# A change to a kernel

A Trainium2 kernel in Tile. Each change is traced through the code before it is run; then its result is given, and at the end why.

## The inputs

From the reference program:

~~~python
D_MODEL = 1024
BATCH = 1
SEQ = 1024
DEPTH = 2
HEAD_DIM = 64
NSA_HEADS = 4
NSA_KV_HEADS = 1
CMP_LEN = 32
CMP_STRIDE = 16
CMP_HIDDEN = 128
SEL_BLOCK = 64
SEL_TOP = 16
NSA_WINDOW = 512
MLA_HEADS = 4
MLA_Q_RANK = 256
MLA_KV_RANK = 128
MLA_NOPE = 64
MLA_ROPE = 32
MLA_V = 64
ROPE_THETA = 10000.0
SWA_HEADS = 8
SWA_KV_HEADS = 1
SWA_WINDOW = 128
REL_BUCKETS = 32
REL_MAX_DIST = 512
N_BIAS_HEADS = NSA_HEADS + SWA_HEADS
Q_BLOCK = 128
NORM_EPS = 1e-6
NEG = -1e30
BIG = 1e9
W_A = NSA_HEADS * HEAD_DIM
W_B = MLA_HEADS * MLA_V
W_C = SWA_HEADS * HEAD_DIM
D_MIX = W_A + W_B + W_C
A_Q = NSA_HEADS * HEAD_DIM
A_KV = 6 * NSA_KV_HEADS * HEAD_DIM
A_GATE = 3 * NSA_HEADS
B_CQ = MLA_Q_RANK
B_CKV = MLA_KV_RANK
B_KR = MLA_ROPE
C_Q = SWA_HEADS * HEAD_DIM
C_KV = 2 * SWA_KV_HEADS * HEAD_DIM
IN_SIZES = (A_Q, A_KV, A_GATE, B_CQ, B_CKV, B_KR, C_Q, C_KV, D_MIX)
D_IN = A_Q + A_KV + A_GATE + B_CQ + B_CKV + B_KR + C_Q + C_KV + D_MIX
_drawn_inputs = setup_inputs
def setup_inputs(seed: int = 0) -> dict:
    key = jax.random.key(seed)
    ks = jax.random.split(key, 14)
    f32 = jnp.float32
    def nrm(k, shape, scale):
        return jax.random.normal(k, shape, f32) * scale
    return {
        'x': nrm(ks[0], (BATCH, SEQ, D_MODEL), 1.0),
        'w_in': nrm(ks[1], (DEPTH, D_MODEL, D_IN), D_MODEL ** -0.5),
        'w_out': nrm(ks[2], (DEPTH, D_MIX, D_MODEL), D_MIX ** -0.5),
        'norm_pre': 1.0 + nrm(ks[3], (DEPTH, D_MODEL), 0.05),
        'norm_post': 1.0 + nrm(ks[4], (DEPTH, D_MODEL), 0.05),
        'cmp_pos': nrm(ks[5], (DEPTH, 2, CMP_LEN, HEAD_DIM), 0.1),
        'cmp_w1': nrm(ks[6], (DEPTH, 2, CMP_LEN * HEAD_DIM, CMP_HIDDEN), (CMP_LEN * HEAD_DIM) ** -0.5),
        'cmp_w2': nrm(ks[7], (DEPTH, 2, CMP_HIDDEN, HEAD_DIM), CMP_HIDDEN ** -0.5),
        'mla_q_norm': 1.0 + nrm(ks[8], (DEPTH, MLA_Q_RANK), 0.05),
        'mla_w_uq': nrm(ks[9], (DEPTH, MLA_Q_RANK, MLA_HEADS * (MLA_NOPE + MLA_ROPE)), MLA_Q_RANK ** -0.5),
        'mla_kv_norm': 1.0 + nrm(ks[10], (DEPTH, MLA_KV_RANK), 0.05),
        'mla_w_ukv': nrm(ks[11], (DEPTH, MLA_KV_RANK, MLA_HEADS * (MLA_NOPE + MLA_V)), MLA_KV_RANK ** -0.5),
        'swa_sinks': nrm(ks[12], (DEPTH, SWA_HEADS), 0.5),
        'rel_bias': nrm(ks[13], (N_BIAS_HEADS, REL_BUCKETS), 0.5),
    }
def setup_inputs(seed=0):
    import zlib
    import numpy as np
    out = dict(_drawn_inputs(seed))
    spreads = {}
    factors = {'mla_q_norm': 3.186, 'swa_sinks': 7.5}
    for name, (base, spread) in spreads.items():
        noise = np.random.default_rng([zlib.crc32(name.encode()), seed]).standard_normal(out[name].shape)
        drawn = base * np.exp(spread * noise) if base else spread * noise
        out[name] = __import__('jax').numpy.asarray(drawn.astype(out[name].dtype))
    for name, factor in factors.items():
        out[name] = (out[name] * factor).astype(out[name].dtype)
    return out
~~~

## The kernel

This version passes the check below.

~~~python
import math
from contextlib import ExitStack
import numpy as np
import concourse.bass as bass
import concourse.tile as tile
from concourse import mybir
from concourse._compat import with_exitstack
from concourse.masks import make_identity
F16 = mybir.dt.float16
F32 = mybir.dt.float32
AF = mybir.ActivationFunctionType
OP = mybir.AluOpType
T = 1024
D = 1024
DEPTH = 2
NT = T // 128
KT = D // 128
EPS = 1e-6
SW = 256.0
SQ = 16.0
SP = 256.0
SM = 16.0
SEVAC = SQ / SW
ALPHA = 0.125 / (SQ * SQ)
ALPHA_B = 96.0 ** -0.5 / (SQ * SQ)
OSCALE = 1.0 / (SP * SQ)
NC_CMP = T // 16 - 1
MASKED = -1e30 / ALPHA
L_A = 1151
L_W = 255
L_C = 383
L_M = 126
O_A = 0
O_W = O_A + L_A
O_C = O_W + L_W
O_M = O_C + L_C
L_ALL = O_M + 16 * L_M
def t5_bucket(dist):
    dist = np.maximum(dist, 0)
    large = 16 + (np.log(np.maximum(dist, 1).astype(np.float32) / np.float32(16))
                  / np.float32(math.log(512 / 16)) * np.float32(16)).astype(np.int32)
    return np.where(dist < 16, dist, np.minimum(large, 31))
def bucket_rows():
    d_a = 1023 - np.arange(L_A)
    d_w = 639 - np.arange(L_W)
    d_c = 255 - np.arange(L_C)
    b, m = np.meshgrid(np.arange(16), np.arange(L_M), indexing="ij")
    d_m = (16 * (63 - m) + b - 31).reshape(-1)
    rows = np.zeros((33, L_ALL), np.float32)
    col = 0
    for d, ok in ((d_a, d_a >= 0), (d_w, d_w < 512), (d_c, (d_c >= 0) & (d_c < 128)), (d_m, d_m >= 0)):
        r = np.where(ok, t5_bucket(d), 32)
        rows[r, col + np.arange(d.size)] = 1.0
        col += d.size
    return rows
def rope_rows():
    half = 16
    inv = np.float32(10000.0) ** (-np.arange(half, dtype=np.float32) / np.float32(half))
    ang = (np.arange(T, dtype=np.float32)[:, None] * inv[None, :]).astype(np.float32)
    c = np.cos(ang.astype(np.float64)).astype(np.float32).T * np.float32(SEVAC)
    s = np.sin(ang.astype(np.float64)).astype(np.float32).T * np.float32(SEVAC)
    r = np.stack([np.tile(np.concatenate([c, c]), (4, 1)), np.tile(np.concatenate([-s, s]), (4, 1))], axis=1)
    return r.reshape(128, 2, 2, 512).transpose(2, 0, 1, 3)
def causal_strip():
    p = np.arange(128)[:, None]
    c = np.arange(128)[None, :]
    return np.where(p - c >= 0, 0.0, -1e30 / ALPHA_B).astype(np.float32)
def row_mask():
    return (np.arange(128) >= 31).astype(np.float32).reshape(128, 1)
@with_exitstack
def trunk(ctx, tc, a, out):
    nc = tc.nc
    pool = ctx.enter_context(tc.tile_pool(name="sb", bufs=1))
    psum = ctx.enter_context(tc.tile_pool(name="ps", bufs=1, space=bass.MemoryType.PSUM))
    uid = [0]
    def sb(shape, dtype, tag, bufs=1):
        uid[0] += 1
        return pool.tile(shape, dtype, tag=tag, name=f"{tag}_{uid[0]}", bufs=bufs)
    def view(base, off, shape, dtype):
        size = math.prod(shape[1:])
        v = base[:shape[0], off:off + (size if dtype == F32 else size // 2)]
        if dtype != F32:
            v = v.bitcast(dtype)
        if len(shape) > 2:
            names = "abcd"[:len(shape) - 1]
            v = v.rearrange(f"p ({' '.join(names)}) -> p {' '.join(names)}", **dict(zip(names, shape[1:])))
        return v
    BUFS = {"S": 3, "T": 2, "O": 1, "J": 2}
    def ps(tag):
        uid[0] += 1
        return psum.tile([128, 512], F32, tag=tag, name=f"ps{tag}_{uid[0]}", bufs=BUFS[tag])
    def split(src, scale, hi, lo):
        nc.scalar.activation(hi, src, AF.Copy, scale=scale)
        nc.vector.scalar_tensor_tensor(lo, src, scale, hi, op0=OP.mult, op1=OP.subtract)
    def dma(o, i):
        nc.sync.dma_start(o, i)
    class Ring:
        def __init__(self, base, off, size, slot=1):
            self.base, self.off, self.size, self.slot, self.at, self.live = base, off, size, slot, 0, []
        def take(self, shape, dtype):
            n = math.prod(shape[1:])
            n = n if dtype == F32 else n // 2
            if self.at + n > self.size:
                self.at = 0
            assert all(b <= self.at or a >= self.at + n for a, b in self.live)
            self.live.append((self.at, self.at + n))
            at = self.off + self.at
            self.at += -(-n // self.slot) * self.slot
            return view(self.base, at, shape, dtype)
        def done(self):
            self.live.pop(0)
    arena = sb([128, 7168], F32, "arena")
    HL = ((0, 0), (0, 1), (1, 0))
    ident = sb([128, 128], F32, "ident")
    make_identity(nc, ident)
    half_neg = sb([128, 8], F32, "halfneg")
    nc.vector.memset(half_neg, -0.5)
    cstrip = sb([128, 128], F32, "cstrip")
    rmask = sb([128, 1], F32, "rmask")
    zero = sb([128, 1], F32, "zero")
    nc.vector.memset(zero, 0.0)
    rows_d = nc.dram_tensor("bias_rows", (12, L_ALL), F32, kind="Internal").ap()
    rep_a = nc.dram_tensor("bias_rows_a", (4, 128, O_C), F32, kind="Internal").ap()
    rep_c = nc.dram_tensor("bias_rows_c", (8, 128, L_C), F32, kind="Internal").ap()
    z_d = nc.dram_tensor("gate_rows", (T, D), F32, kind="Internal").ap()
    x1_d = nc.dram_tensor("x_mid", (T, D), F32, kind="Internal").ap()
    def turn_by_dma(o, i):
        nc.sync.dma_start_transpose(o, i)
    def rstd_of(dst, ss, scale, n):
        nc.vector.tensor_scalar(dst, ss, scale, EPS, op0=OP.mult, op1=OP.add)
        nc.gpsimd.tensor_tensor(dst, dst, half_neg[:, :n], op=OP.pow)
    def row_bc(src, l, n):
        return bass.AP(tensor=src.tensor, offset=src.offset + l * n, ap=[[0, 128], [1, n]])
    def rows_ap(h, off, ap):
        return bass.AP(tensor=rows_d.tensor, offset=rows_d.offset + h * L_ALL + off, ap=ap)
    def strip_ap(r, h, off, n):
        pitch = r.shape[2]
        return bass.AP(tensor=r.tensor, offset=r.offset + h * 128 * pitch + off + 127, ap=[[pitch - 1, 128], [1, n]])
    plan = []
    for l in range(DEPTH):
        plan += [(l, g, h) for g in (10, 0, 12, 13, 1, 11, 4, 5, 3, 2, 6, 7, 8, 9, 20, 21, 22, 23) for h in range(2)]
    loaded = {}
    pending = list(plan)
    SIZE = {10: 8 * 204, 11: 1536}
    def load_next():
        if not pending:
            return
        l, g, h = pending.pop(0)
        n = SIZE.get(g, 2048) // 2
        ws = sb([128, T], F32, "ringS", 3)
        if g < 10:
            src = a["w_in"][l, g]
        elif g == 10:
            src = a["w_v"][l]
        elif g == 11:
            src = a["w_up"][l]
        elif g < 20:
            src = a["cmp_w1"][l, g - 12]
        else:
            src = a["w_out"][l, :, (g - 20) * 2048:(g - 19) * 2048]
        dma(ws[:, :n], src[:, h * n:(h + 1) * n])
        loaded[l, g, h] = ws
    def split_half(l, g, h, hi, lo):
        n = SIZE.get(g, 2048) // 2
        ws = loaded.pop((l, g, h))
        split(ws[:, :n], SW, hi[:, h * n:(h + 1) * n], lo[:, h * n:(h + 1) * n])
    def split_into(l, g, hi, lo):
        for h in range(2):
            split_half(l, g, h, hi, lo)
            load_next()
    def bias_setup():
        relT = sb([33, 12], F32, "relT")
        nc.vector.memset(relT[32:33, :], MASKED)
        dma(relT[:32, :], a["relT"])
        nc.vector.tensor_scalar(relT[:32, :], relT[:32, :], 1.0 / ALPHA, None, op0=OP.mult)
        for c0 in range(0, L_ALL, 1024):
            n = min(1024, L_ALL - c0)
            oh = arena[:33, 2048 + c0 % 2048:2048 + c0 % 2048 + T]
            dma(oh[:, :n], a["buckets"][:, c0:c0 + n])
            rw = arena[:12, 4096 + c0 % 2048:4096 + c0 % 2048 + T]
            for s in range(0, n, 512):
                m = min(512, n - s)
                p = ps("S")
                nc.tensor.matmul(p[:12, :m], relT, oh[:, s:s + m], start=True, stop=True)
                nc.scalar.activation(rw[:, s:s + m], p[:12, :m], AF.Copy)
            dma(rows_d[:, c0:c0 + n], rw[:, :n])
        for h in range(4):
            dma(rep_a[h], rows_ap(h, 0, [[0, 128], [1, O_C]]))
        for h in range(8):
            dma(rep_c[h], rows_ap(4 + h, O_C, [[0, 128], [1, L_C]]))
    def normed(hT, xt, xn, gpre, t, hl=None):
        ss = sb([128, 1], F32, "ss", 3)
        nc.scalar.activation(xn, xt, AF.Square, accum_out=ss)
        rs = sb([128, 1], F32, "rs", 3)
        rstd_of(rs, ss, 1.0 / D, 1)
        nc.vector.scalar_tensor_tensor(xn, xt, rs, gpre, op0=OP.mult, op1=OP.mult)
        if hl is not None:
            split(xn, 1.0, hl[:, 0], hl[:, 1])
            for i in range(2):
                turn_by_dma(hT[:, i, :, t * 128:(t + 1) * 128], hl[:, i])
            return
        for h in range(2):
            p = ps("T")
            for k in range(4):
                c = (4 * h + k) * 128
                nc.tensor.transpose(p[:, k * 128:(k + 1) * 128], xn[:, c:c + 128], ident)
            split(p.rearrange("p (k t) -> p k t", k=4), 1.0, hT[:, 0, 4 * h:4 * h + 4, t * 128:(t + 1) * 128],
                  hT[:, 1, 4 * h:4 * h + 4, t * 128:(t + 1) * 128])
    def first_norm(hT):
        r = sb([128, 4128], F32, "R16")
        gpre = view(arena, 0, [128, D], F32)
        for t in range(NT):
            xt = view(r, 1024 * (t % 4), [128, D], F32)
            dma(xt, a["x"][t * 128:(t + 1) * 128, :])
            if t == 0:
                dma(gpre, row_bc(a["norm_pre"], 0, D))
            if t in (1, 2, 3):
                load_next()
            normed(hT, xt, sb([128, D], F32, ("x", "tmp")[t % 2]), gpre, t)
    class Layer:
        pass
    def project(L, wh, sub, c, p):
        w = wh.rearrange("p s (k c) -> p s k c", k=KT)
        for k in range(KT):
            for i, (x, y) in enumerate(HL):
                nc.tensor.matmul(p, w[:, x, k, sub * 128:(sub + 1) * 128], L.hT[:, y, k, c * 512:(c + 1) * 512],
                                 start=(k == 0 and i == 0), stop=(k == KT - 1 and i == 2))
    def by_token(L, wh, width, t, p):
        w = wh.rearrange("p s (k c) -> p s k c", k=KT)
        for k in range(KT):
            for i, (x, y) in enumerate(((0, 0), (1, 0), (0, 1))):
                nc.tensor.matmul(p, L.hT[:, y, k, t * 128:(t + 1) * 128], w[:, x, k, :width],
                                 start=(k == 0 and i == 0), stop=(k == KT - 1 and i == 2))
    def split_w(l, g, base=None):
        n = SIZE.get(g, 2048)
        wh = view(sb([128, 2048], F32, "W", 2) if base is None else base, 0, [128, 2, n], F16)
        split_into(l, g, wh[:, 0], wh[:, 1])
        return wh
    def parts_of(L, p, scale=SEVAC):
        L.ntmp += 1
        t = view(L.sz, 512 * (L.ntmp % 2), [128, 2, 512], F16)
        split(p, scale, t[:, 0], t[:, 1])
        return t
    def all_parts(L, p, c):
        if c == 0:
            L.npair += 1
            L.pair = view(L.sz if L.npair % 2 else sb([128, D], F32, "x"), 0, [128, 2, T], F16)
        cs = slice(c * 512, (c + 1) * 512)
        split(p, SEVAC, L.pair[:, 0, cs], L.pair[:, 1, cs])
        return L.pair if c else None
    def stack(L, p, dst, h, c):
        t = all_parts(L, p, c)
        if t is not None:
            dma(dst[0:64, h], t[:64, 0])
            dma(dst[64:128, h], t[:64, 1])
            dma(dst[64:128, h + 1], t[64:, 0])
            dma(dst[0:64, h + 1], t[64:, 1])
    def rope_table(c):
        t = view(sb([128, D], F32, "x"), 0, [128, 2, 512], F32)
        dma(t, a["rope"][c])
        return t
    def turned(u, us, v, vs, table):
        t = view(sb([128, D], F32, "tmp"), 0, [128, 2, 512], F32)[us]
        nc.vector.tensor_tensor(t[:, 0], u[us], table[us, 0], op=OP.mult)
        nc.vector.tensor_tensor(t[:, 1], v[vs], table[vs, 1], op=OP.mult)
        nc.vector.tensor_tensor(t[:, 0], t[:, 0], t[:, 1], op=OP.add)
        return t[:, 0]
    def latent_tile(L, p, n, xn):
        ss = sb([128, 1], F32, "ss", 3)
        nc.scalar.activation(xn, p, AF.Square, scale=1.0 / SW, accum_out=ss)
        rs = sb([128, 1], F32, "rs", 3)
        rstd_of(rs, ss, 1.0 / n, 1)
        nc.vector.tensor_scalar(xn, p, rs, 1.0 / SW, op0=OP.mult, op1=OP.mult)
    def gained(ps_, g, hi, lo):
        nc.scalar.activation(hi, ps_, AF.Copy, scale=g)
        nc.vector.scalar_tensor_tensor(lo, ps_, g, hi, op0=OP.mult, op1=OP.subtract)
    def compress(L, l, w0):
        xs = [view(L.r, 1040 * s, [128, 2, 16, 65], F16) for s in range(2)]
        pe = sb([128, 2, 16], F32, "pe")
        dma(pe, a["cmp_pos"][l])
        for s in range(2):
            split(pe[:, s], SQ, xs[s][:, 0, :, 64], xs[s][:, 1, :, 64])
        for c in range(2):
            p = ps("J")
            project(L, w0, 1, c, p)
            for s in range(2):
                v = p[64 * s:64 * s + 64].rearrange("p (c j o) -> p o j c", j=8, o=2)
                for o in range(2):
                    dst = xs[s][64 * o:64 * o + 64, :, :8, 32 * c:32 * c + 32]
                    split(v[:, o], SEVAC, dst[:, 0], dst[:, 1])
        return xs
    def compress_hidden(L, l, xs):
        hid = L.hid = sb([128, 2, 64], F32, "hid")
        nc.vector.memset(hid, 0.0)
        hb = sb([128, 2], F32, "hb")
        w2 = L.w2 = sb([128, 192], F32, "w2")
        dma(w2, a["cmp_w2"][l])
        for s in range(2):
            nc.vector.tensor_copy(xs[s][:, :, 8:, 0:64], xs[s][:, :, :8, 1:65])
            w1 = split_w(l, 12 + s, arena[:, 2048 * (s + 1):2048 * (s + 2)])
            p = ps("J")
            for j in range(16):
                for i, (x, y) in enumerate(HL):
                    nc.tensor.matmul(p[:, :65], w1[:, x, j * 128:(j + 1) * 128], xs[s][:, y, j, :],
                                     start=(j == 0 and i == 0), stop=(j == 15 and i == 2))
            nc.vector.tensor_scalar(hb[:, s:s + 1], p[:, 64:65], 1.0 / (SW * SQ), None, op0=OP.mult)
            nc.scalar.activation(hid[:, s, :NC_CMP], p[:, :NC_CMP], AF.Silu, bias=hb[:, s:s + 1], scale=1.0 / (SW * SQ))
    def compressed(L):
        hid, w2 = L.hid, L.w2
        L.KM = sb([128, 2, 64], F16, "KM")
        L.VM = sb([128, 2, 2, 64], F16, "VM")
        nc.vector.memset(L.VM, 0.0)
        p = ps("T")
        nc.tensor.matmul(p[:, :64], w2[:, :128], hid[:, 0], start=True, stop=True)
        split(p[:, :64], SQ, L.KM[:, 0], L.KM[:, 1])
        for half in range(2):
            nc.tensor.matmul(p[64 * half:64 * half + 64, 128:192], hid[:, 1], w2[:, 128:], start=True, stop=True)
        for half in range(2):
            r = slice(64 * half, 64 * half + 64)
            split(p[r, 128:192], SQ, L.VM[r, half, 0], L.VM[r, half, 1])
    def first(L, l, wv):
        L.ntmp = L.npair = 0
        L.sz = sb([128, D], F32, "sz", 2)
        r = L.r = sb([128, 4128], F32, "R16")
        L.ckv = view(r, 0, [128, 2, T], F16)
        L.nrm = view(r, 1024, [128, 2, 2, 512], F16)
        L.up = view(r, 2080, [128, 2, 1536], F16)
        L.xn = [view(r, 3616 + 256 * i, [128, 256], F32) for i in range(2)]
        L.V = sb([128, 2, NT, 192], F16, "V")
        L.G = sb([128, NT, 12], F32, "G")
        for t in range(NT):
            p = ps("J")
            by_token(L, wv, 204, t, p[:, :204])
            split(p[:, :192], SEVAC, L.V[:, 0, t], L.V[:, 1, t])
            nc.vector.tensor_copy(L.G[:, t], p[:, 192:204])
        w0 = split_w(l, 0)
        xs = compress(L, l, w0)
        L.KA = sb([128, 2, 2, T], F16, "KA")
        for c in range(2):
            cs = slice(c * 512, (c + 1) * 512)
            p = ps("J")
            project(L, w0, 0, c, p)
            t = all_parts(L, p, c)
        for w in range(2):
            for half in range(2):
                dma(L.KA[half * 64:half * 64 + 64, w], t[w * 64:w * 64 + 64])
        compress_hidden(L, l, xs)
        nc.scalar.activation(L.G, L.G, AF.Sigmoid, scale=1.0 / SW)
        for h in range(4):
            nc.vector.tensor_mul(L.G[:, 0, 3 * h:3 * h + 1], L.G[:, 0, 3 * h:3 * h + 1], rmask)
        L.stC = view(arena, 0, [128, 8, 256], F32)
        for h in range(8):
            dma(L.stC[:, h], strip_ap(rep_c, h, 0, 256))
        L.nsink = sb([128, 8], F32, "nsink")
        dma(L.nsink, row_bc(a["sinks"], l, 8))
        nc.vector.tensor_scalar(L.nsink, L.nsink, -1.0, None, op0=OP.mult)
        L.gcols = sb([128, 3], F32, "gcols")
        dma(L.gcols, a["lat_norm"][l])
        L.w1 = split_w(l, 1)
        L.KC = sb([128, 2, T], F16, "KC")
        L.KB = sb([96, 4, 2, T], F16, "KB")
        for c in range(2):
            cs = slice(c * 512, (c + 1) * 512)
            table = rope_table(c)
            p = ps("J")
            project(L, L.w1, 0, c, p)
            split(p[:64], SEVAC, L.KC[:64, 0, cs], L.KC[:64, 1, cs])
            v = turned(p, slice(64, 96), p, slice(96, 128), table)
            split(v, 1.0, L.KB[64:96, 0, 0, cs], L.KB[64:96, 0, 1, cs])
        dma(L.KC[64:], L.KC[:64])
        for h in range(1, 4):
            dma(L.KB[64:96, h], L.KB[64:96, 0])
        split_into(l, 11, L.up[:, 0], L.up[:, 1])
        w4 = split_w(l, 4)
        L.QC = sb([128, 8, T], F16, "QC")
        for s in range(2):
            for c in range(2):
                p = ps("J")
                project(L, w4, s, c, p)
                stack(L, p, L.QC, 2 * s, c)
            if s == 0:
                compressed(L)
    def second(L, l):
        up = L.up
        w1 = L.w1.rearrange("p s (k c) -> p s k c", k=KT)[:, :, :, 128:]
        for c in range(2):
            pt = ps("T")
            for t in range(4):
                p = ps("J")
                tok = slice((4 * c + t) * 128, (4 * c + t + 1) * 128)
                for k in range(KT):
                    for i, (x, y) in enumerate(((0, 0), (1, 0), (0, 1))):
                        nc.tensor.matmul(p[:, :128], L.hT[:, y, k, tok], w1[:, x, k],
                                         start=(k == 0 and i == 0), stop=(k == KT - 1 and i == 2))
                xn = L.xn[t % 2][:, :128]
                latent_tile(L, p[:, :128], 128, xn)
                nc.tensor.transpose(pt[:, t * 128:(t + 1) * 128], xn, ident)
                yield 1.4
            cs = slice(c * 512, (c + 1) * 512)
            gained(pt, L.gcols[:, 2:3], L.ckv[:, 0, cs], L.ckv[:, 1, cs])
        w5 = split_w(l, 5)
        for s in range(2):
            for c in range(2):
                p = ps("J")
                project(L, w5, s, c, p)
                stack(L, p, L.QC, 4 + 2 * s, c)
                yield 5.2
        for i in range(2):
            for c in range(2):
                cs = slice(c * 512, (c + 1) * 512)
                p = ps("J")
                for k, (x, y) in enumerate(HL):
                    nc.tensor.matmul(p, up[:, x, 1024 + i * 128:1024 + (i + 1) * 128], L.ckv[:, y, cs],
                                     start=(k == 0), stop=(k == 2))
                t = all_parts(L, p, c)
                yield 0.7
            for w in range(2):
                dma(L.KB[:64, 2 * i + w], t[w * 64:w * 64 + 64])
        L.VB = sb([128, 2, NT, 256], F16, "VB")
        for t in range(NT):
            p = ps("J")
            for k, (x, y) in enumerate(HL):
                nc.tensor.matmul(p[:, :256], L.ckv[:, y, t * 128:(t + 1) * 128], up[:, x, 1280:1536],
                                 start=(k == 0), stop=(k == 2))
            split(p[:, :256], SEVAC, L.VB[:, 0, t], L.VB[:, 1, t])
            yield 0.4
        w3 = split_w(l, 3)
        L.QB = sb([96, 4, 2, T], F16, "QB")
        nrm = L.nrm
        for c in range(2):
            cs = slice(c * 512, (c + 1) * 512)
            for t in range(4):
                p = ps("J")
                by_token(L, w3, 256, 4 * c + t, p[:, :256])
                latent_tile(L, p[:, :256], 256, L.xn[t % 2])
                pt = ps("T")
                for k in range(2):
                    nc.tensor.transpose(pt[:, k * 128:(k + 1) * 128], L.xn[t % 2][:, k * 128:(k + 1) * 128], ident)
                for k in range(2):
                    gained(pt[:, k * 128:(k + 1) * 128], L.gcols[:, k:k + 1],
                           nrm[:, 0, k, t * 128:(t + 1) * 128], nrm[:, 1, k, t * 128:(t + 1) * 128])
                yield 2.8
            def group(g):
                p = ps("J")
                for k in range(2):
                    for i, (x, y) in enumerate(HL):
                        nc.tensor.matmul(p, up[:, x, k * 512 + g * 128:k * 512 + (g + 1) * 128], nrm[:, y, k],
                                         start=(k == 0 and i == 0), stop=(k == 1 and i == 2))
                return p
            for g in range(2):
                t = parts_of(L, group(g))
                for w in range(2):
                    dma(L.QB[:64, 2 * g + w, :, cs], t[w * 64:w * 64 + 64])
                yield 1.3
            table = rope_table(c)
            t = parts_of(L, turned(group(2), slice(0, 128), group(3), slice(0, 128), table), 1.0)
            for h in range(4):
                dma(L.QB[64:96, h, :, cs], t[32 * h:32 * h + 32])
            yield 2.6
        w2 = split_w(l, 2)
        L.QA = sb([128, 4, T], F16, "QA")
        for s in range(2):
            for c in range(2):
                p = ps("J")
                project(L, w2, s, c, p)
                stack(L, p, L.QA, 2 * s, c)
                yield 5.2
    def gate_path(L, l):
        zs = sb([128, D], F32, "sz", 2)
        w = split_w(l, 6)
        for g in range(6, 10):
            nxt = split_w(l, g + 1) if g < 9 else None
            for t in range(NT if g < 9 else 2):
                gate_columns(L, w, g, t, zs)
                yield 2.6
            w, L.wz = nxt, w
        L.zs = zs
    def gate_columns(L, w, g, t, zs):
        q = t // 2
        zt = view(zs, q % 2 * 512, [128, 2, 256], F32)
        p = ps("J")
        by_token(L, w, 256, t, p[:, :256])
        nc.scalar.activation(zt[:, t % 2], p[:, :256], AF.Copy, scale=1.0 / SW)
        if t % 2:
            dma(z_d[q * 256:(q + 1) * 256, (g - 6) * 256:(g - 5) * 256].rearrange("(t p) c -> p t c", p=128), zt)
    def ttr(o, i0, i1, alpha, init, acc):
        nc.vector.tensor_tensor_reduce(o, i0, i1, -alpha, init, OP.add, OP.min, acc)
    def expo(b, mx, sm):
        nc.scalar.activation(b, b, AF.Exp, bias=mx, scale=-1.0, accum_out=sm)
    BIGF = 3.0e38
    def own(q, h, n, qt):
        return q[:, h:h + n, qt * 128:(qt + 1) * 128].bitcast(F32)
    class Unit:
        def __init__(self, L, kind, qt, h, group, last, rings):
            self.rings = rings
            self.by_dma = len(rings) > 2 and qt >= BY_DMA[kind]
            self.L, self.kind, self.qt, self.h, self.group, self.last = L, kind, qt, h, group, last
            nk = 128 * (qt + 1)
            self.weight = {"slc": nk, "win": min(nk, 640), "cmp": 200, "swa": min(2 * nk, 512), "mla": nk}[kind] + 200
        def score(u):
            L, qt, kind, g = u.L, u.qt, u.kind, u.group
            if "mx" not in g:
                g["mx"] = sb([128, 8], F32, "mx", 4)
                g["sm"] = sb([128, 6], F32, "sm", 4)
            mx, sm = g["mx"], g["sm"]
            qs = slice(qt * 128, (qt + 1) * 128)
            u.pv = []
            if kind == "cmp":
                if "cm" not in g["tile"]:
                    cm = g["tile"]["cm"] = view(L.r, 3072 + 256 * (qt % 2), [128, 4, 64], F32)
                    for i in range(8):
                        dma(cm[i * 16:(i + 1) * 16, :, :NC_CMP],
                            rows_ap(0, O_M + 63 - 8 * qt - i, [[L_M, 16], [L_ALL, 4], [1, NC_CMP]]))
                cm = g["tile"]["cm"]
                b = u.b = u.rings[0].take([128, 128], F32)
                p = ps("S")
                for j in range(2):
                    h = u.h + j
                    r = slice(j * 64, j * 64 + 64)
                    for s in range(2):
                        nc.tensor.matmul(p[:, r], L.QA[:, h, qs], L.KM[:, s], start=(s == 0), stop=(s == 1))
                    ttr(b[:, r], p[:, r], cm[:, h], ALPHA, BIGF, mx[:, 3 * j:3 * j + 1])
                    expo(b[:, r], mx[:, 3 * j:3 * j + 1], sm[:, 3 * j:3 * j + 1])
                    u.pv.append((0, 3 * j, L.VM[:, j]))
                return
            if kind == "swa":
                k0 = max(0, qt - 1)
                nk = 128 * (qt + 1 - k0)
                p = ps("S")
                b = u.b = u.rings[0].take([128, 2 * nk], F32)
                for j in range(2):
                    h = u.h + j
                    col = h % 4
                    r = slice(j * nk, j * nk + nk)
                    for s in range(2):
                        nc.tensor.matmul(p[:, r], L.QC[:, h, qs], L.KC[:, s, k0 * 128:k0 * 128 + nk],
                                         start=(s == 0), stop=(s == 1))
                    ttr(b[:, r], p[:, r], L.stC[:, h, 256 - nk:], ALPHA, L.nsink[:, h:h + 1], mx[:, col:col + 1])
                    expo(b[:, r], mx[:, col:col + 1], sm[:, col:col + 1])
                    for i in range(nk // 128):
                        u.pv.append((len(u.pv), col, L.V[:, :, k0 + i, 128:192]))
                return
            h = u.h
            runs = [(max(0, qt - 3), qt + 1)]
            if qt > 3:
                runs.append((0 if kind != "win" else qt - 4, qt - 3))
            if kind == "mla":
                alpha, col, mid = ALPHA_B, h, 4 + h
                pairs = [(L.QB[:, h, x, qs], L.KB[:, h, y]) for x, y in HL]
            else:
                w = 0 if kind == "slc" else 1
                alpha, col, mid = ALPHA, 3 * (h % 2) + 1 + w, 6 + h % 2
                pairs = [(L.QA[:, h, qs], L.KA[:, w, s]) for s in range(2)]
            todo = []
            c = 0
            b = u.b = u.rings[0].take([128, sum(128 * (k1 - k0) for k0, k1 in runs)], F32)
            for k0, k1 in runs:
                n = 128 * (k1 - k0)
                p = ps("S")
                for i, (q, k) in enumerate(pairs):
                    nc.tensor.matmul(p[:, :n], q, k[:, k0 * 128:k1 * 128], start=(i == 0), stop=(i == len(pairs) - 1))
                if kind == "mla":
                    f = n if k1 <= qt else n - 128
                    cut = [(0, f, zero.to_broadcast([128, f]))] * (f > 0)
                    cut += [(f, 128, cstrip)] * (f < n)
                elif k1 > qt:
                    cut = [(0, n, L.stA[:, h, 768 - n:])]
                elif kind == "win":
                    cut = [(0, 128, L.stA[:, h, :128])]
                else:
                    f = n - 128
                    cut = [(0, f, L.stA[:, h, 128:129].to_broadcast([128, f]))] * (f > 0)
                    cut += [(f, 128, L.stA[:, h, 128:256])]
                for o, m, strip in cut:
                    todo.append((c + o, m, p[:, o:o + m], strip))
                for k in range(k0, k1):
                    v = L.VB[:, :, k, h * 64:(h + 1) * 64] if kind == "mla" else L.V[:, :, k, w * 64:(w + 1) * 64]
                    u.pv.append((len(u.pv), col, v))
                c += n
            init = BIGF
            for i, (o, m, src, strip) in enumerate(todo):
                acc = mx[:, col:col + 1] if i == len(todo) - 1 else mx[:, mid:mid + 1]
                ttr(b[:, o:o + m], src, strip, alpha, init, acc)
                init = acc
            expo(b[:, :c], mx[:, col:col + 1], sm[:, col:col + 1])
        def turn(u):
            n = u.b.shape[1] // 128
            u.pt = u.rings[1].take([128, 2, n, 128], F16)
            if u.by_dma:
                hl = view(u.rings[2](u), 0, [128, 2, 128 * n], F16)
                split(u.b, SP, hl[:, 0], hl[:, 1])
                turn_by_dma(u.pt.rearrange("p s k q -> p (s k) q"), hl.rearrange("p s k -> p (s k)"))
                u.rings[0].done()
                return
            for g in range(0, n, 4):
                m = min(4, n - g)
                p = ps("T")
                for i in range(m):
                    nc.tensor.transpose(p[:, i * 128:(i + 1) * 128], u.b[:, (g + i) * 128:(g + i + 1) * 128], ident)
                split(p[:, :m * 128].rearrange("p (k t) -> p k t", k=m), SP, u.pt[:, 0, g:g + m], u.pt[:, 1, g:g + m])
            u.rings[0].done()
        def values(u):
            g = u.group
            if "O" not in g:
                g["O"] = ps("O")
            last = {key: n for n, (_, key, _) in enumerate(u.pv)}
            seen = set()
            for n, (i, key, v) in enumerate(u.pv):
                for j, (x, y) in enumerate(HL):
                    nc.tensor.matmul(g["O"][:, key * 64:(key + 1) * 64], u.pt[:, x, i, :], v[:, y],
                                     start=(key not in seen and j == 0), stop=(last[key] == n and j == 2))
                seen.add(key)
            u.rings[1].done()
            if u.last:
                getattr(u, "end_" + u.last)()
        def end_swa(u):
            L, g = u.L, u.group
            h0 = u.h // 4 * 4
            sm, mx = g["sm"][:, :4], g["mx"][:, :4]
            e = sb([128, 4], F32, "es", 2)
            nc.vector.tensor_sub(e, mx, L.nsink[:, h0:h0 + 4])
            nc.scalar.activation(e, e, AF.Exp)
            nc.vector.tensor_add(sm, sm, e)
            rc = sb([128, 6], F32, "rc", 3)
            nc.vector.reciprocal(rc[:, :4], sm)
            nc.vector.tensor_scalar(rc[:, :4], rc[:, :4], OSCALE, None, op0=OP.mult)
            nc.vector.tensor_tensor(own(L.QC, h0, 4, u.qt), g["O"][:, :256].rearrange("p (k d) -> p k d", d=64),
                                    rc[:, :4].unsqueeze(2).to_broadcast([128, 4, 64]), op=OP.mult)
        def end_win(u):
            L, g = u.L, u.group
            h0 = u.h // 2 * 2
            rc = sb([128, 6], F32, "rc", 3)
            nc.vector.reciprocal(rc, g["sm"])
            nc.vector.scalar_tensor_tensor(rc, rc, OSCALE, L.G[:, u.qt, 3 * h0:3 * h0 + 6], op0=OP.mult, op1=OP.mult)
            t = sb([128, D], F32, "tmp")[:, :384]
            tv = t.rearrange("p (h b d) -> p h b d", h=2, b=3)
            nc.vector.tensor_tensor(t.rearrange("p (k d) -> p k d", d=64),
                                    g["O"][:, :384].rearrange("p (k d) -> p k d", d=64),
                                    rc.unsqueeze(2).to_broadcast([128, 6, 64]), op=OP.mult)
            nc.gpsimd.tensor_tensor(tv[:, :, 0], tv[:, :, 0], tv[:, :, 1], op=OP.add)
            nc.gpsimd.tensor_tensor(own(L.QA, h0, 2, u.qt), tv[:, :, 0], tv[:, :, 2], op=OP.add)
        def end_mla(u):
            L, g, qt = u.L, u.group, u.qt
            sz = g["sz"]
            rc = sb([128, 6], F32, "rc", 3)
            nc.vector.reciprocal(rc[:, :4], g["sm"][:, :4])
            nc.vector.tensor_scalar(rc[:, :4], rc[:, :4], OSCALE, None, op0=OP.mult)
            for h in range(4):
                s = sz[:, 256 + h * 64:256 + (h + 1) * 64]
                nc.vector.scalar_tensor_tensor(s, g["O"][:, h * 64:(h + 1) * 64], rc[:, h:h + 1], s,
                                               op0=OP.mult, op1=OP.mult)
    BY_DMA = {"cmp": NT, "slc": 3, "win": 3, "swa": 1, "mla": 0}
    def run(units, filler, total, lag_t, lag_v):
        whole = sum(u.weight for u in units) or 1
        done = spent = 0.0
        more = True
        n = len(units)
        for i in range(n + lag_v):
            if i < n:
                units[i].score()
                done += units[i].weight
            if 0 <= i - lag_t < n:
                units[i - lag_t].turn()
            if 0 <= i - lag_v < n:
                units[i - lag_v].values()
            while more and spent < total * done / whole:
                w = next(filler, None)
                more = w is not None
                spent += w or 0
        for _ in filler:
            pass
    def swa_units(L):
        r = []
        part = sb([128, D], F32, "sz", 2)
        def hl(u):
            return part[:, 256 * (u.h % 4):256 * (u.h % 4) + 512]
        rings = Ring(arena, 2048, 2560), Ring(arena, 4608, 2560), hl
        for hg in (0, 4):
            for qt in range(NT):
                g = {}
                r.append(Unit(L, "swa", qt, hg, g, None, rings))
                r.append(Unit(L, "swa", qt, hg + 2, g, "swa", rings))
        return r
    def nsa_units(L):
        r = []
        part = sb([128, D], F32, "sz", 2)
        part2 = sb([128, D], F32, "KC")
        def hl(u):
            return part if u.kind == "slc" else part2
        rings = Ring(arena, 0, 3584), Ring(arena, 3584, 3584), hl
        for qt in range(NT):
            tile = {}
            for h in (0, 2):
                g = {"tile": tile}
                r.append(Unit(L, "cmp", qt, h, g, None, rings))
                for j in range(2):
                    r.append(Unit(L, "slc", qt, h + j, g, None, rings))
                    r.append(Unit(L, "win", qt, h + j, g, "win" if j else None, rings))
        return r
    def third(L, l):
        L.r = sb([128, 4128], F32, "R16")
        L.stA = view(L.r, 0, [128, 4, 768], F32)
        for i in range(2):
            nc.vector.memset(view(L.r, 3072 + 256 * i, [128, 4, 64], F32)[:, :, 63:], MASKED)
        for h in range(4):
            dma(L.stA[:, h, :128], strip_ap(rep_a, h, O_W, 128))
            dma(L.stA[:, h, 128:], strip_ap(rep_a, h, O_A + 384, 640))
    AHEAD = 2
    ZDONE = NT - 3
    def last_phase(L, l, x_src, x_dst):
        mts = [view(arena, 1024, [128, 2, KT, 128], F16), sb([128, 2, KT, 128], F16, "V")]
        hT = None
        if l + 1 < DEPTH:
            gpre = view(arena, 0, [128, D], F32)
            dma(gpre, row_bc(a["norm_pre"], l + 1, D))
        r = sb([128, 4128], F32, "R16")
        wo = [view(r, 2048 * i, [128, 2, 2, D], F16) for i in range(2)]
        gpost = sb([128, D], F32, "KC")
        dma(gpost, row_bc(a["norm_post"], l, D))
        def weights():
            halves = [(l, 20 + i, h) for i in range(4) for h in range(2)] + [(l + 1, 10, h) for h in range(2)]
            for n, (li, g, h) in enumerate(halves):
                if li == l:
                    if n == 2 * len(wo):
                        wo.append(view(sb([128, 2048], F32, "W", 2), 0, [128, 2, 2, D], F16))
                    w = wo[g - 20].rearrange("p s k c -> p s (k c)")
                elif li < DEPTH:
                    if h == 0:
                        nxt["wv"] = view(sb([128, 2048], F32, "KA"), 0, [128, 2, SIZE[10]], F16)
                    w = nxt["wv"]
                if li < DEPTH:
                    split_half(li, g, h, w[:, 0], w[:, 1])
                if n in (5, 8):
                    nxt["hl", n == 8] = view(sb([128, T], F32, "ringS", 3), 0, [128, 2, D], F16)
                else:
                    load_next()
                yield
        nxt = {}
        rings = Ring(arena, 2048, 3072, T), Ring(arena, 5120, 2048, T)
        turn_at, values_at = 1, 2
        if l + 1 == DEPTH:
            turn_at, values_at = 1, 4
            rings = rings[0], Ring(arena, 5120, 2048)
        tiles = [{} for _ in range(NT)]
        units = []
        def room(qt):
            if l + 1 < DEPTH or qt < 2:
                return rings
            if "room" not in nxt:
                spare = sb([128, 8192], F32, "HT")
                def hl(u):
                    return spare[:, 4096 + 2048 * (u.h % 2):]
                nxt["room"] = Ring(spare, 0, 4096, T), hl
            return (rings[0],) + nxt["room"]
        n = 4 * NT
        def gate(qt):
            sz = tiles[qt]["sz"] = sb([128, D], F32, "sz", 2)
            dma(sz, z_d[qt * 128:(qt + 1) * 128, :])
            nc.scalar.activation(sz, sz, AF.Silu)
            for c, q, h in ((0, L.QA, 4), (512, L.QC, 8)):
                s = sz[:, c:c + 64 * h].rearrange("p (k d) -> p k d", d=64)
                nc.gpsimd.tensor_tensor(s, s, own(q, 0, h, qt), op=OP.mult)
        def mixed(qt):
            g = tiles[qt]
            hl = nxt["hl", 0]
            split(g["sz"], SM, hl[:, 0], hl[:, 1])
            g["mt"] = mts[qt % 2]
            turn_by_dma(g["mt"].rearrange("p s k q -> p (s k) q"), hl.rearrange("p s k -> p (s k)"))
        def product(qt, q):
            g = tiles[qt]
            h = q // 2
            cs = slice(h * 512, (h + 1) * 512)
            if q == 0:
                g["y"] = sb([128, D], F32, "tmp")
                g["ss"] = sb([128, 2], F32, "ssy", 3)
                g["x"] = sb([128, D], F32, "x")
                dma(g["x"], x_src[qt * 128:(qt + 1) * 128, :])
            if q % 2 == 0:
                g["p"] = ps("J")
            p = g["p"]
            for k in range(4 * (q % 2), 4 * (q % 2) + 4):
                for i, (x, w) in enumerate(HL):
                    nc.tensor.matmul(p, g["mt"][:, x, k], wo[k // 2][:, w, k % 2, cs],
                                     start=(k == 0 and i == 0), stop=(k == KT - 1 and i == 2))
            if q % 2:
                y = g["y"][:, cs]
                nc.vector.tensor_tensor(y, p, gpost[:, cs], op=OP.mult)
                nc.scalar.activation(p, p, AF.Square, scale=D ** -0.5, accum_out=g["ss"][:, h:h + 1])
        def outcome(qt):
            g = tiles[qt]
            xt, y, ss = g["x"], g["y"], g["ss"]
            rs = sb([128, 1], F32, "rs", 3)
            nc.vector.tensor_scalar(rs, ss[:, 0:1], ss[:, 1:2], EPS * (SM * SW) ** 2, op0=OP.add, op1=OP.add)
            nc.gpsimd.tensor_tensor(rs, rs, half_neg[:, :1], op=OP.pow)
            nc.vector.scalar_tensor_tensor(xt, y, rs, xt, op0=OP.mult, op1=OP.add)
            dma(x_dst[qt * 128:(qt + 1) * 128, :], xt)
            if hT is not None:
                normed(hT, xt, y, gpre, qt, nxt["hl", 1])
        prep = weights()
        gate(0)
        for i in range(n + values_at + AHEAD + 5):
            if i < n:
                if i % 4 == 0:
                    qt = i // 4
                    units += [Unit(L, "mla", qt, h, tiles[qt], "mla" if h == 3 else None, room(qt)) for h in range(4)]
                units[i].score()
            if 0 <= i - turn_at < n:
                units[i - turn_at].turn()
            if 0 <= i - values_at < n:
                units[i - values_at].values()
            if i + 2 < NT:
                gate_columns(L, L.wz, 9, i + 2, L.zs)
            if i == ZDONE and l + 1 < DEPTH:
                hT = sb([128, 2, KT, T], F16, "HT")
            if i % 4 == 2 and i // 4 + 1 < NT:
                gate(i // 4 + 1)
            next(prep, None)
            if i in (0, 6):
                next(prep, None)
            t, j = divmod(i - values_at - 3, 4)
            if j == 0 and 0 <= t < NT:
                mixed(t)
            t, j = divmod(i - values_at - 3 - AHEAD, 4)
            if 0 <= t < NT:
                product(t, j)
            if j == 0 and 0 < t <= NT:
                outcome(t - 1)
        for _ in range(2):
            load_next()
        return hT, nxt.get("wv")
    hT = sb([128, 2, KT, T], F16, "HT")
    first_norm(hT)
    dma(cstrip, a["causal"])
    dma(rmask, a["row_mask"])
    bias_setup()
    wv = view(sb([128, 2048], F32, "KA"), 0, [128, 2, SIZE[10]], F16)
    split_into(0, 10, wv[:, 0], wv[:, 1])
    for l in range(DEPTH):
        L = Layer()
        L.hT = hT
        first(L, l, wv)
        run(swa_units(L), second(L, l), 80.0, 2, 4)
        third(L, l)
        run(nsa_units(L), gate_path(L, l), 75.0, 2, 4)
        hT, wv = last_phase(L, l, a["x"] if l == 0 else x1_d, x1_d if l < DEPTH - 1 else out)
def lay_out(inp):
    f = {k: np.asarray(v) for k, v in inp.items()}
    w = f["w_in"]
    o = np.cumsum([0, 256, 384, 12, 256, 128, 32, 512, 128, 1024])
    aq, akv, ag, bcq, bckv, bkr, cq, ckv, z = [np.arange(o[i], o[i + 1]) for i in range(9)]
    kv = [akv[64 * i:64 * i + 64] for i in range(6)]
    swap = np.concatenate([bkr[16:], bkr[:16]])
    groups = [np.concatenate([kv[2], kv[4], kv[0], kv[1]]),
              np.concatenate([ckv[:64], bkr, swap, bckv]),
              aq, bcq, cq[:256], cq[256:], z[:256], z[256:512], z[512:768], z[768:]]
    cols = np.stack(groups)
    def by_partition(m):
        n = m.shape[-1]
        return np.ascontiguousarray(m.reshape(DEPTH, KT, 128, n).transpose(0, 2, 1, 3).reshape(DEPTH, 128, KT * n))
    d = {"x": f["x"].reshape(T, D)}
    d["w_in"] = np.stack([by_partition(w[:, :, c]) for c in cols], axis=1)
    d["w_v"] = by_partition(w[:, :, np.concatenate([kv[3], kv[5], ckv[64:], ag])])
    d["w_out"] = by_partition(f["w_out"])
    uq = f["mla_w_uq"].reshape(DEPTH, 256, 4, 96)
    uq = np.concatenate([uq[..., :64].reshape(DEPTH, 256, 256), uq[..., 64:].reshape(DEPTH, 256, 128),
                         np.roll(uq[..., 64:], 16, axis=-1).reshape(DEPTH, 256, 128)], axis=-1).reshape(DEPTH, 2, 128, 512)
    uq = uq.transpose(0, 2, 1, 3).reshape(DEPTH, 128, 1024)
    ukv = f["mla_w_ukv"].reshape(DEPTH, 128, 4, 128)
    d["w_up"] = np.concatenate([uq, ukv[..., :64].reshape(DEPTH, 128, 256),
                                ukv[..., 64:].reshape(DEPTH, 128, 256)], axis=-1)
    d["lat_norm"] = np.concatenate([f["mla_q_norm"].reshape(DEPTH, 2, 128), f["mla_kv_norm"].reshape(DEPTH, 1, 128)],
                                   axis=1).transpose(0, 2, 1)
    d["cmp_w1"] = f["cmp_w1"].reshape(DEPTH, 2, 16, 128, 128).transpose(0, 1, 3, 2, 4).reshape(DEPTH, 2, 128, 2048)
    w2 = f["cmp_w2"]
    d["cmp_w2"] = np.concatenate([w2[:, 0], w2[:, 0], w2[:, 1]], axis=-1)
    d["cmp_pos"] = f["cmp_pos"].reshape(DEPTH, 2, 16, 128).transpose(0, 3, 1, 2)
    d["norm_pre"] = f["norm_pre"]
    d["norm_post"] = f["norm_post"]
    d["sinks"] = f["swa_sinks"]
    d["relT"] = f["rel_bias"].T
    d["buckets"] = bucket_rows()
    d["rope"] = rope_rows()
    d["causal"] = causal_strip()
    d["row_mask"] = row_mask()
    return {k: np.ascontiguousarray(v) for k, v in d.items()}
_INS = ['x', 'w_in', 'w_out', 'norm_pre', 'norm_post', 'cmp_pos', 'cmp_w1', 'cmp_w2', 'mla_q_norm', 'mla_w_uq',
        'mla_kv_norm', 'mla_w_ukv', 'swa_sinks', 'rel_bias']
_OUTS = [((1, 1024, 1024), 'float32')]
def kernel(**inputs):
    import concourse.bacc as _bacc
    from concourse.bass_utils import run_bass_kernel_spmd as _run
    nc = _bacc.Bacc("TRN2", target_bir_lowering=False, num_devices=1)
    arrays, aps = {}, {}
    for name, v in lay_out({k: inputs[k] for k in _INS}).items():
        arrays[f"in_{name}_dram"] = v
        aps[name] = nc.dram_tensor(f"in_{name}_dram", v.shape, mybir.dt.from_np(v.dtype), kind="ExternalInput").ap()
    out = nc.dram_tensor("out_0_dram", _OUTS[0][0], F32, kind="ExternalOutput").ap()
    with tile.TileContext(nc) as tc:
        trunk(tc, aps, out.rearrange("b t d -> (b t) d"))
    r = _run(nc, [arrays], core_ids=[0])
    return r.results[0]["out_0_dram"]
~~~

## The check

Each version is built for the chip and then run in the instruction-level simulator with its race detector on. The run must end, and the outputs must be finite and agree with the reference within bounds. A version can fail by a data race, a semaphore race, a deadlock, NaN or inf, wrong values, a read of memory that it has not written, or a refusal by the build. The simulator fills memory that was never written with NaN and refuses most reads of bytes that still belong to an earlier tile. Tile gives a tile its slot at its first write; tiles of one tag take their slots in the order in which the code first writes them, while other ready work may be reordered; a deadlock over slots is found when the kernel is built.

## Change 1, to the kernel above

~~~diff
--- before.py
+++ after.py
@@ -383,27 +383,34 @@
     def second(L, l):
         up = L.up
         w1 = L.w1.rearrange("p s (k c) -> p s k c", k=KT)[:, :, :, 128:]
-        for c in range(2):
-            pt = ps("T")
-            for t in range(4):
-                p = ps("J")
-                tok = slice((4 * c + t) * 128, (4 * c + t + 1) * 128)
-                for k in range(KT):
-                    for i, (x, y) in enumerate(((0, 0), (1, 0), (0, 1))):
-                        nc.tensor.matmul(p[:, :128], L.hT[:, y, k, tok], w1[:, x, k],
-                                         start=(k == 0 and i == 0), stop=(k == KT - 1 and i == 2))
-                xn = L.xn[t % 2][:, :128]
-                latent_tile(L, p[:, :128], 128, xn)
-                nc.tensor.transpose(pt[:, t * 128:(t + 1) * 128], xn, ident)
-                yield 1.4
-            cs = slice(c * 512, (c + 1) * 512)
-            gained(pt, L.gcols[:, 2:3], L.ckv[:, 0, cs], L.ckv[:, 1, cs])
+        held = {}
+        def latent_turn(t):
+            if t % 4 == 0:
+                held["pt"] = ps("T")
+            pt = held["pt"]
+            nc.tensor.transpose(pt[:, t % 4 * 128:(t % 4 + 1) * 128], L.xn[t % 2][:, :128], ident)
+            if t % 4 == 3:
+                cs = slice(t // 4 * 512, (t // 4 + 1) * 512)
+                gained(pt, L.gcols[:, 2:3], L.ckv[:, 0, cs], L.ckv[:, 1, cs])
+        for t in range(NT):
+            p = ps("J")
+            tok = slice(t * 128, (t + 1) * 128)
+            for k in range(KT):
+                for i, (x, y) in enumerate(((0, 0), (1, 0), (0, 1))):
+                    nc.tensor.matmul(p[:, :128], L.hT[:, y, k, tok], w1[:, x, k],
+                                     start=(k == 0 and i == 0), stop=(k == KT - 1 and i == 2))
+            latent_tile(L, p[:, :128], 128, L.xn[t % 2][:, :128])
+            if t:
+                latent_turn(t - 1)
+            yield 1.4
         w5 = split_w(l, 5)
         for s in range(2):
             for c in range(2):
                 p = ps("J")
                 project(L, w5, s, c, p)
                 stack(L, p, L.QC, 4 + 2 * s, c)
+                if s == 0 and c == 0:
+                    latent_turn(NT - 1)
                 yield 5.2
         for i in range(2):
             for c in range(2):
@@ -427,26 +434,22 @@
         w3 = split_w(l, 3)
         L.QB = sb([96, 4, 2, T], F16, "QB")
         nrm = L.nrm
-        for c in range(2):
+        def query_turn(t):
+            pt = ps("T")
+            ts = slice(t % 4 * 128, (t % 4 + 1) * 128)
+            for k in range(2):
+                nc.tensor.transpose(pt[:, k * 128:(k + 1) * 128], L.xn[t % 2][:, k * 128:(k + 1) * 128], ident)
+            for k in range(2):
+                gained(pt[:, k * 128:(k + 1) * 128], L.gcols[:, k:k + 1], nrm[:, 0, k, ts], nrm[:, 1, k, ts])
+        def group(g):
+            p = ps("J")
+            for k in range(2):
+                for i, (x, y) in enumerate(HL):
+                    nc.tensor.matmul(p, up[:, x, k * 512 + g * 128:k * 512 + (g + 1) * 128], nrm[:, y, k],
+                                     start=(k == 0 and i == 0), stop=(k == 1 and i == 2))
+            return p
+        def queries(c):
             cs = slice(c * 512, (c + 1) * 512)
-            for t in range(4):
-                p = ps("J")
-                by_token(L, w3, 256, 4 * c + t, p[:, :256])
-                latent_tile(L, p[:, :256], 256, L.xn[t % 2])
-                pt = ps("T")
-                for k in range(2):
-                    nc.tensor.transpose(pt[:, k * 128:(k + 1) * 128], L.xn[t % 2][:, k * 128:(k + 1) * 128], ident)
-                for k in range(2):
-                    gained(pt[:, k * 128:(k + 1) * 128], L.gcols[:, k:k + 1],
-                           nrm[:, 0, k, t * 128:(t + 1) * 128], nrm[:, 1, k, t * 128:(t + 1) * 128])
-                yield 2.8
-            def group(g):
-                p = ps("J")
-                for k in range(2):
-                    for i, (x, y) in enumerate(HL):
-                        nc.tensor.matmul(p, up[:, x, k * 512 + g * 128:k * 512 + (g + 1) * 128], nrm[:, y, k],
-                                         start=(k == 0 and i == 0), stop=(k == 1 and i == 2))
-                return p
             for g in range(2):
                 t = parts_of(L, group(g))
                 for w in range(2):
@@ -457,6 +460,15 @@
             for h in range(4):
                 dma(L.QB[64:96, h, :, cs], t[32 * h:32 * h + 32])
             yield 2.6
+        for t in range(NT):
+            p = ps("J")
+            by_token(L, w3, 256, t, p[:, :256])
+            latent_tile(L, p[:, :256], 256, L.xn[t % 2])
+            if t:
+                query_turn(t - 1)
+            yield 2.8
+            if t == 4:
+                yield from queries(0)
         w2 = split_w(l, 2)
         L.QA = sb([128, 4, T], F16, "QA")
         for s in range(2):
@@ -464,7 +476,11 @@
                 p = ps("J")
                 project(L, w2, s, c, p)
                 stack(L, p, L.QA, 2 * s, c)
+                if s == 0 and c == 0:
+                    query_turn(NT - 1)
                 yield 5.2
+                if s == 0 and c == 1:
+                    yield from queries(1)
     def gate_path(L, l):
         zs = sb([128, D], F32, "sz", 2)
         w = split_w(l, 6)
@@ -638,7 +654,8 @@
                                     g["O"][:, :384].rearrange("p (k d) -> p k d", d=64),
                                     rc.unsqueeze(2).to_broadcast([128, 6, 64]), op=OP.mult)
             nc.gpsimd.tensor_tensor(tv[:, :, 0], tv[:, :, 0], tv[:, :, 1], op=OP.add)
-            nc.gpsimd.tensor_tensor(own(L.QA, h0, 2, u.qt), tv[:, :, 0], tv[:, :, 2], op=OP.add)
+            for j in range(2):
+                nc.gpsimd.tensor_tensor(own(L.QA, h0 + j, 1, u.qt), tv[:, j:j + 1, 0], tv[:, j:j + 1, 2], op=OP.add)
         def end_mla(u):
             L, g, qt = u.L, u.group, u.qt
             sz = g["sz"]
~~~

### Trace

1. The hunks in order.
 - Latent loop of `second`: two nested loops become one over `NT`. The transpose for tile t-1 is issued after tile t's projection. It touches PSUM tags J and T, `L.xn`, `L.ckv`.
 - w5 loop: `latent_turn(NT - 1)` runs after the first stack.
 - Query part: `query_turn`, `group` and generator `queries(c)` are defined. They touch `nrm`, `L.xn`, `up`, `L.QB`, `L.sz`, and tags x, tmp, T, J.
 - New query loop over t, with `queries(0)` at t == 4.
 - w2 loop: `query_turn(7)` after the first stack, `queries(1)` after s=0, c=1.
 - `end_win`: one gpsimd add becomes two, one per head.

2. Does the delayed latent transpose read the right tile in `L.xn`? Trip t=0 writes xn[0] with no turn. Trip t=1 writes xn[1], then `latent_turn(0)` reads xn[0]. Trip t=2 overwrites xn[0] only after that read in code order. Middle trip t=4 writes xn[0], and `latent_turn(3)` reads xn[1]. Trip t=7 writes xn[1] and turns tile 6 from xn[0]. Tile 7 stays in xn[1] until `latent_turn(7)`. Between them lie `split_w(l, 5)`, one `project` and one `stack`; the stack uses pair storage, not R16. The next xn writer is the w3 loop. The offsets 3616 to 4128 lie after `up`, which ends at 2080+1536 = 3616. No overwrite is found.

3. Is `held["pt"]` the right bank tile and complete? A new T tile comes at t=0 and t=4 of `latent_turn`. Turns 0..3 fill columns 0..511, and `gained` at turn 3 writes `ckv` columns 0:512. Turns 4..7 fill the second tile, and turn 7 writes 512:1024. The full-width `gained` therefore follows four transposes each time. Each `ckv` column is written before the `up` loop reads it, since turn 7 sits at s=0, c=0 of w5. These transposes do not accumulate into older values, so sharing one bank between them is sound by the Trainium skill's PSUM page: four transposes packed into a bank are fine because nothing accumulates.

4. Can a held T tile starve the two T slots? Only one latent T tile is live at once: turn 3 evacuates before turn 4 takes another. The other user in this phase is `Unit.turn`, and only when qt = 0, because `BY_DMA["swa"]` is 1. Weights are 456 for qt 0 and 712 otherwise, whole = 4*456 + 28*712 = 21760. The T turns of units 0 and 1 fall at i=2 and i=3. At i=3 the target is 80*2336/21760 = 8.59, so seven latent yields have run. At i=4 the target is 11.206, above 11.2, so the filler passes straight on into the w5 step containing turn 7. Each unit's T tile is evacuated by its own `split`, with no need for the held one. The w5 weights need a W slot, and w4's last use is already past, so no cycle forms.

5. Do the second-half units still find their queries? Units with hg=4 start at i=16 and read `L.QC` heads 4..7. After i=15 the target is 40. Latent yields total 8*1.4 = 11.2 and w5 yields 4*5.2 = 20.8, together 32. All w5 stacks are emitted before spent reaches 40. The yield values up to here are unaltered, so this closes.

6. `nrm` holds four tiles only, indexed by t % 4. Is it overwritten before use? At t=1, 2, 3, 4 the loop turns 0..3. At t=4, after the yield, `queries(0)` issues `group(0)` to `group(3)`, which read all of `nrm`. Turn 4 comes at t=5 and rewrites slice 0 after those reads; Tile orders the WAR. Turns 5 and 6 come at t=6 and t=7, turn 7 in the w2 loop at s=0, c=0. `queries(1)` comes after s=0, c=1. Both halves are complete when read.

7. xn across `queries(0)`: xn[0] holds tile 4. `queries` writes L.sz, x, tmp and QB, not xn, so turn 4 at t=5 finds it. For turn 7, xn[1] holds tile 7 with no writer between. The local `t` inside `queries` is that generator's own, so `if t == 4` and the outer loop are not disturbed; likewise its parameter `c` leaves the w2 loop's `c` alone.

8. Pair storage around `queries(1)`: `npair` is 1 for KA, 2 and 3 for w4, 4 and 5 for w5, 6 and 7 for KB. So w2 s=0 takes 8 (tag x) and s=1 takes 9 (L.sz). Would `rope_table` claim the single x slot while pair 8 is half filled? `queries(1)` starts only after c=1, when `stack` has issued all four DMAs from pair 8. The rope tile waits for them, and its own last reader is `turned`. Pair 9 then overwrites L.sz after the DMAs out of `parts_of`. Within `queries`, two uses of `parts_of` alternate between offsets 0 and 512, each 512 words; the third rewrites the first after its DMAs by tracked dependency. No x tile is live at both sides.

9. J slots: `turned(group(2), ..., group(3), ...)` holds two J tiles, equal to `BUFS["J"]`. At t=4 the by_token tile has been consumed by `latent_tile`; at s=0, c=1 the project tile has been consumed by the `split` in `stack`. No third J tile is needed to release those two.

10. Lifetimes of weights and `up`: the plan order 5, 3, 2 matches the split order. w3 is last read at t=7, w2 is split after it, and `queries(1)` reads `up` in R16. `run` drains the filler before `third` takes a new R16. `L.QB` is complete by then, before the mla units; `L.QA` is complete before `nsa_units` are scored.

11. `end_win`: `own(L.QA, h0 + j, 1, qt)` is [128, 1, 128] F16 viewed as [128, 1, 64] F32. `tv[:, j:j + 1, 0]` and `tv[:, j:j + 1, 2]` are [128, 1, 64]. Shapes match, all operands are in SBUF, and GpSimd is legal for them. Together j=0, 1 write exactly the old bytes. Could head h0+j's queries for this qt still be needed? The group's cmp, slc and win scores for both heads were issued before `values` of its last unit, and each score reads only its own head and qt. The preceding in-place sum over b=0, 1 is a Pool write read by Pool on the same partitions, hence the same core, and Tile tracks the dependency.

12. Shapes in `query_turn`: the transposes fill `pt[:, :256]`, and `gained` takes 128 columns with `gcols` k into `nrm[:, s, k, ts]`, as wide as the source. The scale columns come from the DMA in `first`.

13. Weighing: the arithmetic stays the same and only issue order moves. The riskiest new access is the reuse of `nrm` by turn 4, closed by `yield from queries(0)` standing before the t=5 trip. Next is the x slot, closed by `if s == 0 and c == 1`. No fault was met, so the forecast is a pass; what remains is unseen slot scheduling in the builder.

Verdict before the run: it passes the check (chance of passing: 91 in 100).

### Result

The version passed the check.

## Why change 1 passed

A near version deadlocked:

~~~text
DeadlockException: Deadlock detected!
Tile VM_895_8400 (needed by I-8401, InstMemset from kernel.py::312) is waiting for a slot of tag 'VM' of pool 'sb' (bufs=1); all of that tag's slots are held by VM_117_991.
Tile W_353_3035 (needed by I-3036, InstActivation from kernel.py::93) is waiting for a slot of tag 'W' of pool 'sb' (bufs=2); all of that tag's slots are held by W_304_2589, W_350_3026.
Tile x_323_2747 (needed by I-2748, InstDMACopy from kernel.py::96) is waiting for a slot of tag 'x' of pool 'sb' (bufs=1); all of that tag's slots are held by x_309_2624.
[cut]
~~~

From that version to this one:

~~~diff
--- before.py
+++ after.py
@@ -480,5 +480,5 @@
                     query_turn(NT - 1)
                 yield 5.2
-                if s == 0 and c == 0:
+                if s == 0 and c == 1:
                     yield from queries(1)
     def gate_path(L, l):
~~~

The tightest place is the single `x` slot, where `bufs` defaults to 1. In w2's s=0 loop, `all_parts` takes an `x` tile at c=0 (`L.npair` is 8, even). It frees it only after `stack` issues its DMAs at c=1. `queries(1)` needs the same tag for its rope table, and `turned(group(2), ..., group(3), ..., table)` holds both `J` slots until that table exists.

Here `if s == 0 and c == 1:` starts `queries(1)` after those DMAs, and nothing they need comes later in code.

With `c == 0` the near version stopped: `x_323_2747`, needed by an `InstDMACopy`, waits for `x_309_2624`. Those are likely the rope table and the half-filled pair. The pair needs w2's c=1 projection, whose `J` tile comes after `group(2)` and `group(3)` in tag order, and these wait for the table. The slot rule comes from the check's text and the message, the cycle from the code. The printed part of the message does not name the `J` link. The `W` and `VM` lines are likely downstream.

The other risk, `nrm` holding four tiles, is closed by `yield from queries(0)` at t == 4 before turn 4, and by turn 7 before `queries(1)`.

On a chip. No chip run of this version is shown, and a pass in the simulator leaves that open.

The trace in hindsight. The forecast was right. Step 8 decided it: it asked whether `rope_table` would claim the `x` slot "while pair 8 is half filled" and closed it with the c=1 placement. The near run confirms that this line carries the load. Step 9's count of two `J` tiles supplies the other half of the cycle, though the trace did not join them.

Step 11 is false in "each score reads only its own head and qt": a cmp score reads two heads, `h = u.h + j` for j in 0, 1. Both lie in the same group and are scored before `end_win`, so its finding stands.

The recounts hold: 21760, 8.59, 11.206, the target 40 against 32, and pairs 8 and 9. The pass settles the doubt about slot scheduling left in step 13 for the build.

To carry over. When a generator step is moved into a loop that fills a single-slot tile over two trips, check that the moved code takes no tile of that tag before the last trip's reads are issued, and count which other slots it holds while waiting.
